# Later placement of the GpSimd output sums in the full attention's query-block loop

A Trainium2 kernel in raw Bass, reviewed for correctness before it was run.

## The reference

~~~python
import math
import jax, jax.numpy as jnp
from jax import lax
import numpy as np
D_MODEL = 1024
BATCH = 1
SEQ = 1024
DEPTH = 1
ML_H = 4
ML_HD = D_MODEL // 8
ML_W = ML_H * ML_HD
ML_CONV = 4
ML_CHUNK = 64
ATT_H = 8
ATT_KV = 2
ATT_HD = 64
ATT_W = ATT_H * ATT_HD
WINDOW = 128
ATT_BLOCK = WINDOW
ROPE_THETA = 10000.0
MIX_W = ML_W + ATT_W
IN_COLS = 4 * ML_W + 2 * ML_H + ATT_W + 2 * ATT_KV * ATT_HD
D_FF = 2816
FFN_CONV = 3
N_MOD = 6
RMS_EPS = 1e-6
def rms_norm(x, g):
    xf = x.astype(jnp.float32)
    y = xf * lax.rsqrt(jnp.mean(xf * xf, axis=-1, keepdims=True) + RMS_EPS)
    return (y * g.astype(jnp.float32)).astype(x.dtype)
def causal_dwconv(x, w, b):
    k_len, ch = w.shape
    y = lax.conv_general_dilated(
        x, w[:, None, :].astype(x.dtype), window_strides=(1,),
        padding=((k_len - 1, 0),), dimension_numbers=("NWC", "WIO", "NWC"),
        feature_group_count=ch)
    return y + b.astype(x.dtype)
def rope(x, pos):
    half = x.shape[-1] // 2
    inv = ROPE_THETA ** (-jnp.arange(half, dtype=jnp.float32) / half)
    ang = pos.astype(jnp.float32)[:, None] * inv[None, :]
    cos = jnp.cos(ang)[None, :, None, :]
    sin = jnp.sin(ang)[None, :, None, :]
    xf = x.astype(jnp.float32)
    x1, x2 = xf[..., :half], xf[..., half:]
    return jnp.concatenate([x1 * cos - x2 * sin, x2 * cos + x1 * sin], axis=-1)
def sliding_window_attention(q, k, v, sinks):
    B, S, H, D = q.shape
    G = k.shape[2]
    R = H // G
    nb = S // ATT_BLOCK
    qb = q.reshape(B, nb, ATT_BLOCK, G, R, D)
    kb = k.reshape(B, nb, ATT_BLOCK, G, D)
    vb = v.reshape(B, nb, ATT_BLOCK, G, D)
    pad = ((0, 0), (1, 0), (0, 0), (0, 0), (0, 0))
    kband = jnp.concatenate([jnp.pad(kb, pad)[:, :-1], kb], axis=2)
    vband = jnp.concatenate([jnp.pad(vb, pad)[:, :-1], vb], axis=2)
    s = jnp.einsum('bnqgrd,bnkgd->bngrqk', qb, kband) * (1.0 / math.sqrt(D))
    qi = jnp.arange(ATT_BLOCK)[:, None] + ATT_BLOCK
    kj = jnp.arange(2 * ATT_BLOCK)[None, :]
    rel = qi - kj
    band = (rel >= 0) & (rel < WINDOW)
    kpos = jnp.arange(nb)[:, None, None] * ATT_BLOCK + kj[None] - ATT_BLOCK
    valid = band[None] & (kpos >= 0)
    s = jnp.where(valid[None, :, None, None], s, -jnp.inf)
    sk = sinks.astype(jnp.float32).reshape(G, R)[None, None, :, :, None, None]
    m = jnp.maximum(jnp.max(s, axis=-1, keepdims=True), sk)
    p = jnp.exp(s - m)
    denom = jnp.sum(p, axis=-1, keepdims=True) + jnp.exp(sk - m)
    p = p / denom
    o = jnp.einsum('bngrqk,bnkgd->bnqgrd', p, vband)
    return o.reshape(B, S, H, D)
def mlstm_chunkwise(q, k, v, i_pre, logf):
    B, S, H, D = q.shape
    L = ML_CHUNK
    nc = S // L
    to_c = lambda t: t.reshape(B, nc, L, H, D).transpose(1, 0, 3, 2, 4)
    to_cg = lambda t: t.reshape(B, nc, L, H).transpose(1, 0, 3, 2)
    causal = jnp.tril(jnp.ones((L, L), dtype=bool))
    def step(carry, xs):
        C, n, m = carry
        qc, kc, vc, ic, fc = xs
        b = jnp.cumsum(fc, axis=-1)
        dmat = jnp.where(causal, b[..., :, None] - b[..., None, :] + ic[..., None, :], -jnp.inf)
        m_inter = b + m[..., None]
        m_t = jnp.maximum(m_inter, jnp.max(dmat, axis=-1))
        w_inter = jnp.exp(m_inter - m_t)
        sqk = jnp.einsum('bhtd,bhsd->bhts', qc, kc) * jnp.exp(dmat - m_t[..., None])
        num = jnp.einsum('bhts,bhsd->bhtd', sqk, vc) + \
            w_inter[..., None] * jnp.einsum('bhvk,bhtk->bhtv', C, qc)
        den = jnp.sum(sqk, axis=-1) + w_inter * jnp.einsum('bhk,bhtk->bht', n, qc)
        h = num / jnp.maximum(jnp.abs(den), jnp.exp(-m_t))[..., None]
        b_last = b[..., -1]
        g = b_last[..., None] - b + ic
        m_new = jnp.maximum(b_last + m, jnp.max(g, axis=-1))
        decay = jnp.exp(b_last + m - m_new)
        ws = jnp.exp(g - m_new[..., None])
        C_new = decay[..., None, None] * C + jnp.einsum('bhsv,bhsk->bhvk', vc * ws[..., None], kc)
        n_new = decay[..., None] * n + jnp.einsum('bhs,bhsk->bhk', ws, kc)
        return (C_new, n_new, m_new), h
    init = (jnp.zeros((B, H, D, D), jnp.float32), jnp.zeros((B, H, D), jnp.float32),
            jnp.zeros((B, H), jnp.float32))
    _, hs = lax.scan(step, init, (to_c(q), to_c(k), to_c(v), to_cg(i_pre), to_cg(logf)))
    return hs.transpose(1, 0, 3, 2, 4).reshape(B, S, H, D)
def token_mixer(h, w_in, ml_conv_w, ml_conv_b, ml_i_b, ml_f_b, ml_norm_g,
                attn_sinks, attn_norm_g, w_out):
    B, S, _ = h.shape
    proj = h @ w_in
    cuts = [2 * ML_W, 3 * ML_W, 4 * ML_W, 4 * ML_W + 2 * ML_H, 4 * ML_W + 2 * ML_H + ATT_W]
    qk_ml, v_ml, o_ml, gates, q_at, kv_at = jnp.split(proj, cuts, axis=-1)
    qk_ml = jax.nn.silu(causal_dwconv(qk_ml, ml_conv_w, ml_conv_b)).astype(jnp.float32)
    q_ml = qk_ml[..., :ML_W].reshape(B, S, ML_H, ML_HD)
    k_ml = qk_ml[..., ML_W:].reshape(B, S, ML_H, ML_HD) * (1.0 / math.sqrt(ML_HD))
    v_ml = v_ml.astype(jnp.float32).reshape(B, S, ML_H, ML_HD)
    gates = gates.astype(jnp.float32)
    i_pre = gates[..., :ML_H] + ml_i_b.astype(jnp.float32)
    logf = jax.nn.log_sigmoid(gates[..., ML_H:] + ml_f_b.astype(jnp.float32))
    h_ml = mlstm_chunkwise(q_ml, k_ml, v_ml, i_pre, logf)
    h_ml = rms_norm(h_ml, ml_norm_g)
    h_ml = h_ml * jax.nn.sigmoid(o_ml.astype(jnp.float32).reshape(B, S, ML_H, ML_HD))
    h_ml = h_ml.reshape(B, S, ML_W).astype(h.dtype)
    pos = jnp.arange(S)
    q_at = rope(q_at.reshape(B, S, ATT_H, ATT_HD), pos)
    k_at = rope(kv_at[..., :ATT_KV * ATT_HD].reshape(B, S, ATT_KV, ATT_HD), pos)
    v_at = kv_at[..., ATT_KV * ATT_HD:].astype(jnp.float32).reshape(B, S, ATT_KV, ATT_HD)
    o_at = sliding_window_attention(q_at, k_at, v_at, attn_sinks).reshape(B, S, ATT_W)
    o_at = rms_norm(o_at, attn_norm_g).astype(h.dtype)
    return jnp.concatenate([h_ml, o_at], axis=-1) @ w_out
def conv_ffn(h, w_up, conv_w, conv_b, w_down):
    u = causal_dwconv(h @ w_up, conv_w, conv_b)
    g, val = u[..., :D_FF], u[..., D_FF:]
    return (jax.nn.gelu(g, approximate=True) * val) @ w_down
def first_inputs(seed: int = 0) -> dict:
    key = jax.random.key(seed)
    ks = jax.random.split(key, 24)
    f32 = jnp.float32
    nrm = lambda k, shp, s: jax.random.normal(k, shp, f32) * s
    gain = lambda k, shp: 1.0 + 0.05 * jax.random.normal(k, shp, f32)
    L = DEPTH
    f_bias = jnp.linspace(3.0, 6.0, ML_H, dtype=f32)[None, :] + nrm(ks[7], (L, ML_H), 0.1)
    return {
        "x": nrm(ks[0], (BATCH, SEQ, D_MODEL), 1.0),
        "c": nrm(ks[1], (BATCH, D_MODEL), 1.0),
        "w_ada": nrm(ks[2], (L, D_MODEL, N_MOD * D_MODEL), 0.5 * D_MODEL ** -0.5),
        "b_ada": nrm(ks[3], (L, N_MOD * D_MODEL), 0.02),
        "pre_mix_g": gain(ks[4], (L, D_MODEL)),
        "w_in": nrm(ks[5], (L, D_MODEL, IN_COLS), D_MODEL ** -0.5),
        "ml_conv_w": nrm(ks[6], (L, ML_CONV, 2 * ML_W), ML_CONV ** -0.5),
        "ml_conv_b": nrm(ks[8], (L, 2 * ML_W), 0.02),
        "ml_i_b": nrm(ks[9], (L, ML_H), 0.1),
        "ml_f_b": f_bias,
        "ml_norm_g": gain(ks[10], (L, ML_H, ML_HD)),
        "attn_sinks": nrm(ks[11], (L, ATT_H), 1.0),
        "attn_norm_g": gain(ks[12], (L, ATT_W)),
        "w_out": nrm(ks[13], (L, MIX_W, D_MODEL), MIX_W ** -0.5),
        "post_mix_g": gain(ks[14], (L, D_MODEL)),
        "pre_ffn_g": gain(ks[15], (L, D_MODEL)),
        "w_up": nrm(ks[16], (L, D_MODEL, 2 * D_FF), D_MODEL ** -0.5),
        "ffn_conv_w": nrm(ks[17], (L, FFN_CONV, 2 * D_FF), FFN_CONV ** -0.5),
        "ffn_conv_b": nrm(ks[18], (L, 2 * D_FF), 0.02),
        "w_down": nrm(ks[19], (L, D_FF, D_MODEL), D_FF ** -0.5),
        "post_ffn_g": gain(ks[20], (L, D_MODEL)),
    }
def first_block(x, c, w_ada, b_ada, pre_mix_g, w_in, ml_conv_w, ml_conv_b, ml_i_b,
              ml_f_b, ml_norm_g, attn_sinks, attn_norm_g, w_out, post_mix_g,
              pre_ffn_g, w_up, ffn_conv_w, ffn_conv_b, w_down, post_ffn_g):
    c_act = jax.nn.silu(c)
    for l in range(DEPTH):
        mod = c_act @ w_ada[l] + b_ada[l]
        sh1, sc1, g1, sh2, sc2, g2 = [t[:, None, :] for t in jnp.split(mod, N_MOD, axis=-1)]
        h = rms_norm(x, pre_mix_g[l]) * (1.0 + sc1) + sh1
        y = token_mixer(h, w_in[l], ml_conv_w[l], ml_conv_b[l], ml_i_b[l], ml_f_b[l],
                        ml_norm_g[l], attn_sinks[l], attn_norm_g[l], w_out[l])
        x = x + g1 * rms_norm(y, post_mix_g[l])
        h = rms_norm(x, pre_ffn_g[l]) * (1.0 + sc2) + sh2
        y = conv_ffn(h, w_up[l], ffn_conv_w[l], ffn_conv_b[l], w_down[l])
        x = x + g2 * rms_norm(y, post_ffn_g[l])
    return x
HEAD_DIM = 64
N_Q_HEADS = 8
N_KV_HEADS = 2
Q_PER_KV = N_Q_HEADS // N_KV_HEADS
ATTN_WIDTH = N_Q_HEADS * HEAD_DIM
KV_WIDTH = N_KV_HEADS * HEAD_DIM
ROPE_PAIRS = HEAD_DIM // 4
Q_BLOCK = 128
POOL_WINDOWS = (2, 4, 8, 16)
N_POOL_GROUPS = len(POOL_WINDOWS)
POOL_WIDTH = D_MODEL - ATTN_WIDTH
POOL_GROUP_DIM = POOL_WIDTH // N_POOL_GROUPS
MIX_WIDTH = ATTN_WIDTH + POOL_WIDTH
IN_WIDTH = ATTN_WIDTH + 2 * KV_WIDTH + POOL_WIDTH
D_FF_2 = ((8 * D_MODEL // 3 + 255) // 256) * 256
GRID_W = 64
EPS = 1e-6
def rmsnorm(x, g):
    xf = x.astype(jnp.float32)
    y = xf * lax.rsqrt(jnp.mean(xf * xf, axis=-1, keepdims=True) + EPS)
    return (y * g.astype(jnp.float32)).astype(x.dtype)
def rope_1d(x, ang):
    xf = x.astype(jnp.float32)
    x1, x2 = jnp.split(xf, 2, axis=-1)
    c = jnp.cos(ang)[None, :, None, :]
    s = jnp.sin(ang)[None, :, None, :]
    return jnp.concatenate([x1 * c - x2 * s, x2 * c + x1 * s], axis=-1).astype(x.dtype)
def axial_rope(x, ang_row, ang_col):
    xr, xc = jnp.split(x, 2, axis=-1)
    return jnp.concatenate([rope_1d(xr, ang_row), rope_1d(xc, ang_col)], axis=-1)
def attention_mixer(q, k, v, q_g, k_g, ang_row, ang_col):
    B, S, _ = q.shape
    q = q.reshape(B, S, N_Q_HEADS, HEAD_DIM)
    k = k.reshape(B, S, N_KV_HEADS, HEAD_DIM)
    v = v.reshape(B, S, N_KV_HEADS, HEAD_DIM)
    q = axial_rope(rmsnorm(q, q_g), ang_row, ang_col)
    k = axial_rope(rmsnorm(k, k_g), ang_row, ang_col)
    n_blk = S // Q_BLOCK
    qb = q.reshape(B, n_blk, Q_BLOCK, N_KV_HEADS, Q_PER_KV, HEAD_DIM).transpose(1, 0, 2, 3, 4, 5)
    scale = HEAD_DIM ** -0.5
    def block(qblk):
        s = jnp.einsum('bqkgd,bskd->bkgqs', qblk, k).astype(jnp.float32) * scale
        p = jax.nn.softmax(s, axis=-1)
        return jnp.einsum('bkgqs,bskd->bqkgd', p.astype(v.dtype), v)
    o = lax.map(block, qb)
    return o.transpose(1, 0, 2, 3, 4, 5).reshape(B, S, ATTN_WIDTH)
def pool_mixer(u, pool_w, pool_b, pool_scale):
    B, S, _ = u.shape
    ug = u.reshape(B, S, N_POOL_GROUPS, POOL_GROUP_DIM)
    uf = ug.astype(jnp.float32)
    csum = jnp.concatenate([jnp.zeros_like(uf[:, :1]), jnp.cumsum(uf, axis=1)], axis=1)
    t = jnp.arange(S)
    pooled = []
    for g, w in enumerate(POOL_WINDOWS):
        lo = jnp.clip(t - w // 2, 0, S)
        hi = jnp.clip(t - w // 2 + w, 0, S)
        cnt = (hi - lo).astype(jnp.float32)[None, :, None]
        cg = csum[:, :, g, :]
        mean = (cg[:, hi] - cg[:, lo]) / cnt
        pooled.append(mean - uf[:, :, g, :])
    pooled = jnp.stack(pooled, axis=1).astype(u.dtype)
    y = jnp.einsum('bgsc,gcd->bsgd', pooled, pool_w) + pool_b[None, None]
    return y.reshape(B, S, POOL_WIDTH) * pool_scale
def second_inputs(seed: int = 0) -> dict:
    key = jax.random.key(seed)
    ks = jax.random.split(key, 14)
    f32 = jnp.float32
    def nrm(k, shape, fan_in):
        return jax.random.normal(k, shape, f32) * fan_in ** -0.5
    def gain(k, shape):
        return 1.0 + 0.05 * jax.random.normal(k, shape, f32)
    res_scale = (2 * DEPTH) ** -0.5
    return {
        "x": jax.random.normal(ks[0], (BATCH, SEQ, D_MODEL), f32),
        "norm1_g": gain(ks[1], (DEPTH, D_MODEL)),
        "w_in": nrm(ks[2], (DEPTH, D_MODEL, IN_WIDTH), D_MODEL),
        "q_norm_g": gain(ks[3], (DEPTH, HEAD_DIM)),
        "k_norm_g": gain(ks[4], (DEPTH, HEAD_DIM)),
        "pool_w": nrm(ks[5], (DEPTH, N_POOL_GROUPS, POOL_GROUP_DIM, POOL_GROUP_DIM), POOL_GROUP_DIM),
        "pool_b": 0.02 * jax.random.normal(ks[6], (DEPTH, N_POOL_GROUPS, POOL_GROUP_DIM), f32),
        "pool_scale": gain(ks[7], (DEPTH, POOL_WIDTH)),
        "w_out": nrm(ks[8], (DEPTH, MIX_WIDTH, D_MODEL), MIX_WIDTH) * res_scale,
        "norm2_g": gain(ks[9], (DEPTH, D_MODEL)),
        "w_gate": nrm(ks[10], (DEPTH, D_MODEL, D_FF_2), D_MODEL),
        "w_up": nrm(ks[11], (DEPTH, D_MODEL, D_FF_2), D_MODEL),
        "w_down": nrm(ks[12], (DEPTH, D_FF_2, D_MODEL), D_FF_2) * res_scale,
    }
def second_block(x, norm1_g, w_in, q_norm_g, k_norm_g, pool_w, pool_b, pool_scale,
              w_out, norm2_g, w_gate, w_up, w_down):
    B, S, _ = x.shape
    rows = S // GRID_W
    row = jnp.repeat(jnp.arange(rows), GRID_W).astype(jnp.float32)
    col = (jnp.arange(S) % GRID_W).astype(jnp.float32)
    inv_freq = ROPE_THETA ** (-jnp.arange(ROPE_PAIRS, dtype=jnp.float32) / ROPE_PAIRS)
    ang_row = row[:, None] * inv_freq[None, :]
    ang_col = col[:, None] * inv_freq[None, :]
    splits = [ATTN_WIDTH, ATTN_WIDTH + KV_WIDTH, ATTN_WIDTH + 2 * KV_WIDTH]
    for l in range(DEPTH):
        h = rmsnorm(x, norm1_g[l])
        proj = h @ w_in[l]
        q, k, v, u = jnp.split(proj, splits, axis=-1)
        a = attention_mixer(q, k, v, q_norm_g[l], k_norm_g[l], ang_row, ang_col)
        p = pool_mixer(u, pool_w[l], pool_b[l], pool_scale[l])
        x = x + jnp.concatenate([a, p], axis=-1) @ w_out[l]
        h = rmsnorm(x, norm2_g[l])
        x = x + (jax.nn.silu(h @ w_gate[l]) * (h @ w_up[l])) @ w_down[l]
    return x
def setup_inputs(seed=0):
    out = dict(first_inputs(seed))
    for name, value in second_inputs(seed + 1).items():
        if name != "x":
            out[name + "_2"] = value
    return out
def reference(
    x, c, w_ada, b_ada, pre_mix_g, w_in, ml_conv_w, ml_conv_b, ml_i_b, ml_f_b, ml_norm_g,
    attn_sinks, attn_norm_g, w_out, post_mix_g, pre_ffn_g, w_up, ffn_conv_w, ffn_conv_b, w_down,
    post_ffn_g, norm1_g_2, w_in_2, q_norm_g_2, k_norm_g_2, pool_w_2, pool_b_2, pool_scale_2,
    w_out_2, norm2_g_2, w_gate_2, w_up_2, w_down_2,
):
    x = first_block(
        x, c, w_ada, b_ada, pre_mix_g, w_in, ml_conv_w, ml_conv_b, ml_i_b, ml_f_b, ml_norm_g,
        attn_sinks, attn_norm_g, w_out, post_mix_g, pre_ffn_g, w_up, ffn_conv_w, ffn_conv_b,
        w_down, post_ffn_g,
    )
    return second_block(
        x, norm1_g_2, w_in_2, q_norm_g_2, k_norm_g_2, pool_w_2, pool_b_2, pool_scale_2, w_out_2,
        norm2_g_2, w_gate_2, w_up_2, w_down_2,
    )
_drawn_inputs = setup_inputs
def setup_inputs(seed=0):
    import zlib
    import numpy as np
    out = dict(_drawn_inputs(seed))
    spreads = {}
    factors = {'pre_mix_g': 3.751,
     'ml_conv_b': 8.0,
     'ml_i_b': 200.0,
     'ml_norm_g': 7.46,
     'attn_sinks': 8.0,
     'attn_norm_g': 4.042,
     'post_mix_g': 3.787,
     'pre_ffn_g': 2.773,
     'ffn_conv_b': 6.994,
     'post_ffn_g': 3.962,
     'norm1_g_2': 2.774,
     'q_norm_g_2': 8.0,
     'k_norm_g_2': 8.0,
     'pool_b_2': 6.442,
     'pool_scale_2': 3.127,
     'norm2_g_2': 7.709}
    for name, (base, spread) in spreads.items():
        noise = np.random.default_rng([zlib.crc32(name.encode()), seed]).standard_normal(out[name].shape)
        drawn = base * np.exp(spread * noise) if base else spread * noise
        out[name] = __import__('jax').numpy.asarray(drawn.astype(out[name].dtype))
    for name, factor in factors.items():
        out[name] = (out[name] * factor).astype(out[name].dtype)
    return out
~~~

## The kernel before

This version passed the check below.

Parts that the change does not touch are left out, as marked.

~~~python
import math
from contextlib import ExitStack
import concourse.bass as bass
from concourse import mybir
F32 = mybir.dt.float32
F32R = mybir.dt.float32r
ALU = mybir.AluOpType
ACT = mybir.ActivationFunctionType
AX = mybir.AxisListType
P = 128
D = 1024
T = 1024
DK = D // P
NB = T // P
HALF = 512
FF = 2816
FT = FF // P
ML_H = 4
ML_W = ML_H * P
GATE_COL = 4 * ML_W
EPS = 1e-6
NEG = -1e30
SC = 0.125
RING = 4
RAW = 2
AHEAD = 2
T_IN = 0
N_IN = 22
T_OUT = T_IN + N_IN
T_FF = T_OUT + DK
# ... lines 31 to 34 left out
N_TILES = T_FF2 + 4
PAR_ROWS = [
# ... lines 37 to 42 left out
PAR = {}
# ... lines 44 to 47 left out
class At:
# ... lines 49 to 52 left out
    def val(self, mul=1, add=0):
        return self.off * mul + add if self.i is None else self.i * (self.per * mul) + (self.off * mul + add)
    def half(self, mul=1, add=0):
        return At(self.off // 2, self.i, self.per // 2).val(mul, add)
# ... lines 57 to 79 left out
def block_kernel(nc, a, out):
    ctx = ExitStack()
    with ctx:
        def sb(name, shape, dt=F32):
            return ctx.enter_context(nc.sbuf_tensor(name, shape, dt))
        sems, cleared = {}, []
        def sem(name):
            if name not in sems:
                sems[name] = cleared.pop() if cleared else ctx.enter_context(nc.semaphore(name))
# ... lines 89 to 108 left out
        with nc.sbuf_tensor("selF", [P, ML_H, P], F32) as select_rows, nc.sbuf_tensor("bandR", [P, 2, 2 * P], F32R) as bandR, \
             nc.sbuf_tensor("gateR", [P, 2, DK, 64], F32R) as gateR, nc.sbuf_tensor("gateF", [P, DK, 64], F32) as gateF:
# ... lines 111 to 114 left out
        with nc.sbuf_tensor("row_hi", [P, RING * D], F32) as row_hi:
            pass
        whi = sb("whi", [P, RING, D], F32R)
        with nc.sbuf_tensor("row_lo", [P, RING * D], F32) as row_lo:
            pass
        wlo = sb("wlo", [P, RING, D], F32R)
        with nc.sbuf_tensor("chunk_work", [P, DK * T], F32) as chunk_work:
            pass
        hhi = sb("hhi", [P, DK, T], F32R)
        with nc.sbuf_tensor("lead_work", [P, DK * T], F32) as lead_work:
# ... lines 125 to 127 left out
        FREE_KB = 71
        ATT_KB = 6
        with nc.sbuf_tensor("arena_lead", [P, (FREE_KB - 32 - ATT_KB) * 256], F32), \
             nc.sbuf_tensor("query_operand", [P, ATT_KB * 256], F32R) as att_r, \
             nc.sbuf_tensor("hid_hi", [P, 4, T], F32R) as hidhi, \
             nc.sbuf_tensor("hid_lo", [P, 4, T], F32R) as hidlo:
            pass
        with nc.sbuf_tensor("sum_hi", [P, DK, T], F32R) as sum_hi, nc.sbuf_tensor("sum_lo", [P, DK, T], F32R) as sum_lo:
# ... lines 136 to 145 left out
        ps = [ctx.enter_context(nc.psum_tensor(f"ps{i}", [P, T], F32)) for i in range(4)]
        up, down = ps[0:2], ps[2:4]
        quad = [up[0], up[1], down[0], down[1]]
        x_park = nc.dram_tensor("x_park", (P, DK, T), F32, kind="Internal").ap()
        spill = nc.dram_tensor("spill", (P, 6, T), F32, kind="Internal").ap()
        q_parts = nc.dram_tensor("query_parts", (P, NB, 4, 2, P), F32, kind="Internal").ap()
# ... lines 152 to 304 left out
        ADA_FIRST = 2
# ... lines 306 to 318 left out
        LN_EXP = "natural_log_exp_and_others"
        def coef_col(c, k):
            return coef[:, 8 * c + k:8 * c + k + 1]
        class Norm:
            def __init__(self, name, src, gain, shift, y=None, y_gain=None, x_in=None, x_back=None, given=None, park=True):
# ... lines 324 to 329 left out
                self.op_hi, self.op_lo = sem(name + "_hi"), sem(name + "_lo")
                self.rounds = 2 if y is not None else 1
                self.sums = [given] if y is None else [given, up[0][:, :]]
                self.rstd = [cbuf[:, 2, :], cbuf[:, 3, :]]
            def sp(self, sp):
                if self.park:
                    if self.y is not None:
                        sp.wait_ge(self.x_sum, DK)
                    sp.dma_start(x_park, self.src).then_inc(self.parked, 16)
# ... lines 339 to 342 left out
            def act(self, act):
# ... lines 344 to 353 left out
                for k in range(DK):
                    act.wait_ge(self.scaled, last * DK + k + 1)
                    if self.shift is None:
                        ins = nc.scalar.activation(hhi[:, k, :], cbuf[:, k % 2, :], ACT.Copy)
                    else:
# ... lines 359 to 369 left out
            def dve(self, dve):
                src, y, last = self.src, self.y, self.rounds - 1
                if y is not None:
                    dve.wait_ge(self.rstd_done, 1)
                    for k in range(DK + 1):
# ... lines 375 to 385 left out
                for k in range(DK + 1):
# ... lines 387 to 392 left out
                    if k >= 1:
                        j = k - 1
                        dve.wait_ge(self.op_hi, j + 1)
                        if self.shift is None:
                            ins = nc.vector.tensor_tensor(hlo[:, j, :], cbuf[:, j % 2, :],
                                                          hhi[:, j, :].bitcast(F32), ALU.subtract)
# ... lines 399 to 406 left out
        with nc.Block("setup") as block:
            @block.gpsimd
            def _(pool):
                ch = Chain(pool, s_pool, pool_n)
                for m in (par_in, identF, onesF, pairF, rotA, rotB, causal, selF, band):
                    ch.step(nc.gpsimd.memset(m[tuple([slice(None)] * len(m.shape))], 1.0 if m is onesF else 0.0))
                ch.step(nc.gpsimd.memset(eps, EPS))
                ch.wait()
# ... lines 415 to 558 left out
        class HalfNorm:
            def __init__(self, name, src, gain, shift, full, y=None, y_gain=None, x_in=None, x_back=None,
                         scaled_y=None, keep=None, back_parts=1):
                self.scaled_y, self.keep, self.back_parts = scaled_y, keep, back_parts
                self.shifted = sem(name + "_shifted") if keep is not None and shift is not None else None
                self.src, self.gain, self.shift, self.full = src, gain, shift, full
                self.y, self.y_gain, self.x_in, self.x_back = y, y_gain, x_in, x_back
                self.rounds = 2 if y is not None else 1
                self.squared = [sem(f"{name}_squares{r}") for r in range(self.rounds)]
                self.added = [sem(f"{name}_squares_added{r}") for r in range(self.rounds)]
# ... lines 569 to 575 left out
            def operand(self, k, tok):
                return cbuf[:, k % 2, tok] if self.keep is None else self.keep[:, k, tok]
            def sums(self, r, h):
                return up[r][:, half(h)]
# ... lines 580 to 651 left out
            def dve_operands(self, dve, h, ks):
                tok, n0 = half(h), h * DK
                for k in ks:
                    if k == 0:
                        dve.wait_ge(self.rstd_done[-1], h + 1)
                    if k < DK:
                        if k >= 2 and self.keep is None:
                            dve.wait_ge(self.op_lo, n0 + k - 1)
                        nc.vector.scalar_tensor_tensor(out=self.operand(k, tok), in0=self.src[:, k, tok], scalar=self.gain(k),
                                                       in1=self.rstd(self.rounds - 1, h), op0=ALU.mult,
                                                       op1=ALU.mult).then_inc(self.scaled, 1)
                    if k >= 1:
                        j = k - 1
                        dve.wait_ge(self.op_hi, n0 + j + 1)
                        if self.shift is None or self.shifted:
                            ins = nc.vector.tensor_tensor(hlo[:, j, tok], self.operand(j, tok),
                                                          hhi[:, j, tok].bitcast(F32), ALU.subtract)
# ... lines 669 to 673 left out
            def act_operands(self, act, h, ks):
                tok = half(h)
                for k in ks:
                    act.wait_ge(self.scaled, h * DK + k + 1)
                    if self.shifted:
                        nc.scalar.activation(self.operand(k, tok), self.operand(k, tok), ACT.Identity, bias=self.shift(k))\
                          .then_inc(self.shifted, 1)
                        act.wait_ge(self.shifted, h * DK + k + 1)
                    if self.shift is None or self.shifted:
                        ins = nc.scalar.activation(hhi[:, k, tok], self.operand(k, tok), ACT.Copy)
                    else:
# ... lines 685 to 727 left out
        LATE = len(late_row)
# ... lines 729 to 732 left out
        LATE_FROM = 8
# ... lines 734 to 739 left out
        rows_dram = nc.dram_tensor("gate_rows", (ML_H, T), F32, kind="Internal").ap()
        gains_dram = nc.dram_tensor("gain_rows", (ML_H, T), F32, kind="Internal").ap()
        gains_stored = sem("gain_rows_stored")
        KEY_SCALE = math.log(float(P) ** -0.5)
# ... lines 744 to 756 left out
        ROPED = (0, 2, 3, 4, 5)
# ... lines 758 to 767 left out
        EXP_FROM = 18
# ... lines 769 to 1037 left out
        VA = P + 1
# ... lines 1039 to 1051 left out
        THREE = 3 * VA
# ... lines 1053 to 1069 left out
        c_turned, c_tokens, c_weights, c_values, c_gain = (
            sem("chunk_" + x) for x in ("turned", "tokens", "weights", "values", "gains"))
        c_main, c_update, c_out = (sem("chunk_" + x) for x in ("outputs", "update", "out_turned"))
        c_state, c_zero, c_last, c_den, c_sq, c_log, c_rstd, c_scaled, c_done, c_gained = (
            sem("chunk_" + x) for x in ("state", "ones", "last_head", "den", "squares", "logs", "rstd", "scaled",
# ... lines 1075 to 1164 left out
        def chunk_pe(pe, keys):
# ... lines 1166 to 1176 left out
            def update(c):
# ... lines 1178 to 1185 left out
                mm.then_inc(c_update, 1)
            def outputs(c):
                pe.wait_ge(c_weights, c + 1)
                pe.wait_ge(c_tokens, c + 1)
# ... lines 1190 to 1217 left out
            for c in range(NB):
                outputs(c)
                if c >= 2:
                    turn_back(c - 2)
# ... lines 1222 to 1305 left out
        def attention(name, full, stage, ka, va, mix=None, following=None):
# ... lines 1307 to 1330 left out
            st = sb(name + "_stats", [P, 2, 24])
            units = 4 if full else 1
            per_n = 2 * units
            names = ["keys", "klo", "zeros", "vturned", "vhi", "vlo", "scores", "neg_max", "exp", "recip", "scaled",
                     "turned", "p_hi", "p_lo", "pv", "out"]
            names += ["out_copy"] if full else ["stat", "sum", "band", "sinks", "sink_arg"]
            S = {x: sem(f"{name}_{x}") for x in names}
# ... lines 1338 to 1350 left out
                def pool_zeros(self, pool):
                    nc.gpsimd.memset(klo[64:128, :, :].bitcast(F32), 0.0).then_inc(S["zeros"], 1)
                    pool.wait_ge(S["zeros"], 1)
                def pool_key(self, pool, g):
                    pool.wait_ge(S["keys"], 2 * g + 2)
                    nc.gpsimd.tensor_tensor(klo[0:64, g, pad:kn], ka[64 * g:64 * g + 64, :],
                                            khh[64 * g:64 * g + 64, g, pad:kn].bitcast(F32), ALU.subtract).then_inc(S["klo"], 1)
                    pool.wait_ge(S["klo"], g + 1)
                def dve_pads(self, dve):
                    nc.vector.memset(klo[0:64, :, 0:P].bitcast(F32), 0.0)
                    nc.vector.memset(khh[:, :, 0:P].bitcast(F32), 0.0)
                    nc.vector.memset(vall[:, 0, :, :].bitcast(F32), 0.0)
                def dve_keys(self, dve, g):
                    dve.wait_ge(S["keys"], 2 * g + 2)
                    k_, hi = ka[64 * g:64 * g + 64, :], khh[64 * g:64 * g + 64, g, pad:kn].bitcast(F32)
                    if full:
                        ins = nc.vector.scalar_tensor_tensor(out=klo[0:64, g, pad:kn], in0=k_, scalar=SC, in1=hi,
                                                             op0=ALU.mult, op1=ALU.subtract)
                    else:
                        ins = nc.vector.tensor_tensor(klo[0:64, g, pad:kn], k_, hi, ALU.subtract)
                    ins.then_inc(S["klo"], 1)
                def dve_values(self, dve):
                    dve.wait_ge(S["vhi"], 1)
                    nc.vector.tensor_tensor(vall[:, pad // P:, :, 0:64], self.turned(),
                                            vall[:, pad // P:, :, 64:128].bitcast(F32), ALU.subtract).then_inc(S["vlo"], 1)
                def pe(self, pe):
                    for c in range(NB):
                        mm = nc.tensor.transpose(down[0][:, c * P:(c + 1) * P], va[:, c * P:(c + 1) * P], identF[:, :])
                    mm.then_inc(S["vturned"], 1)
            lead = stage(Keys())
            ps_t = down[0]
            ps_o = [down[1][:, 0:512], down[1][:, 512:1024] if full else down[1][:, 0:512]]
            def query_blocks(eng, ahead, body):
                ahead()
                body(At(0), True)
                with eng.Fori(0, 3 if full else 2) as i:
                    body(At(1, i, 2), True)
                    body(At(2, i, 2), True)
                if not full:
                    body(At(5), True)
                    body(At(6), True)
                body(At(7), False)
            def mixing(n, at):
                return not full and n.i is None and n.off == at
            def norm(n, e):
                return (n, e) if e < per_n else (n + 1, e - per_n)
            def unit(n, e):
                return At(n.off * per_n + e, n.i, n.per * per_n)
            def group(n, e):
                return At(n.off * 2 + e // units, n.i, n.per * 2)
            def ge(eng, s, at, add=0):
                if at.off + add > 0:
                    eng.wait_ge(s, at.val(add=add))
            def tokens(n):
                return bass.ds(n.val(P), P)
            def closes(e):
                return e % units == units - 1
            def half_of(pt, e, h):
                if full:
                    return pt.rearrange("p k (r q) -> p k r q", q=P)[:, 4 * h:4 * h + 4, e % 4, :]
                return pt[:, h, :]
            def half_src(h):
                v = ps_t[:, h * HALF:(h + 1) * HALF]
                return v.rearrange("p (k q) -> p k q", q=P) if full else v
            def gr_before(n, e):
                if e > 0:
                    return group(n, e - 1) if closes(e - 1) else None
                return None if n.off == 0 and n.i is None else group(n, 0) + (-1)
            def group_under(n, e):
                if not full:
                    return gr_before(n, e)
                if e < units and n.off == 0 and n.i is None:
                    return None
                return group(n, e) + (-1)
            def gr_closed(n, e):
                if not full:
                    return gr_before(n, e)
                return group_under(n, e) if closes(e) else None
            def side(gr):
                return (gr.off % 2) if full else 0
            parts = 4 if full else 1
            first_block = At(0)
            with nc.Block(name) as block:
                def gpsimd_program(pool):
                    def band(n):
                        ge(pool, S["pv"], At(2 * n.off, n.i, 2 * n.per), -2)
                        nc.gpsimd.tensor_copy(vband[n.off % 2],
                                              lflat[:, bass.ds(n.val(256, o), 512)]).then_inc(S["band"], 1)
                    def outputs(n, gr, g):
                        pool.wait_ge(S["out_copy"], gr.val(add=1))
                        for half in range(2):
                            o_, t_ = (v[0:64, :].rearrange("p (j s t) -> p j s t", s=2, t=P)[:, :, half, :] for v in (osum, otmp))
                            ins = nc.gpsimd.tensor_tensor(qa[64 * half:64 * half + 64, 2 * g:2 * g + 2, tokens(n)],
                                                          o_, t_, ALU.add)
                        ins.then_inc(S["out"], 1)
                        pool.wait_ge(S["out"], gr.val(add=1))
                    def ahead():
                        lead.pool(pool)
                        if not full:
                            pool.wait_ge(S["vlo"], 1)
                            band(At(0))
                            mix.pool_high(pool, 0)
                    def body(n, more):
                        for e in range(per_n):
                            u, sl = unit(n, e), e % 2
                            pool.wait_ge(S["recip"], u.val(add=1))
                            q = 1 if full else 4
                            p = prob[sl].rearrange("p (r k) -> p r k", k=T // q)
                            nc.gpsimd.tensor_tensor(p, p, st[:, sl, 16:16 + q].unsqueeze(2).to_broadcast([P, q, T // q]),
                                                    ALU.mult).then_inc(S["scaled"], 1)
                            if mixing(n, 0):
                                mix.pool_high(pool, 1 + e)
                            if mixing(n, 5) and e == 0:
                                pool.wait_ge(S["out"], NB)
                            if mixing(n, 5) or mixing(n, 6):
                                mix.pool_square(pool, 2 * (n.off - 5) + e)
                            if mixing(n, 6) and e == 0:
                                mix.pool_add(pool, 0)
                            if mixing(n, 7) and e == 0:
                                mix.pool_add(pool, 1)
                            gr = gr_closed(n, e)
                            if gr is not None and full:
                                outputs(n if e >= units else n + (-1), gr, 1 - e // units)
                        if not full and more:
                            band(n + 1)
                        if not full and not more:
                            clear(pool, used_up)
                    query_blocks(pool, ahead, body)
                    if full:
                        outputs(At(NB - 1), group(At(NB - 1), per_n - 1), 1)
                        lead.pool_last(pool)
                        following.pool(pool)
                if full:
                    block.gpsimd(gpsimd_program)
                q_in = [[sem(f"{name}_queries{j}_{b}") for b in range(2)] for j in range(parts)]
                @block.sync
                def _(sp):
                    def fetch(n):
                        q = qsts[n.off % 2].rearrange("p j s t -> p (j s t)").bitcast(F32)
                        w = 1024 // parts
                        src = q_parts[:, bass.ds(n.val(), 1), :, :, :].rearrange("p n j s t -> p (n j s t)")
                        ge(sp, S["scores"], unit(n, 0), -per_n)
                        if n.off == 1:
                            sp.wait_ge(S["scores"], 1)
                        for j in range(parts):
                            if full and n.off == 0 and n.i is None:
                                lead.sp_query(sp, j)
                            sp.dma_start(q[:, j * w:(j + 1) * w], src[:, j * w:(j + 1) * w]).then_inc(q_in[j][n.off % 2], 16)
                    def body(n, more):
                        if more:
                            fetch(n + 1)
                    if full:
                        lead.sp(sp)
                        query_blocks(sp, lambda: fetch(first_block), body)
                        following.sp(sp)
                    else:
                        lead.sp(sp, lambda: fetch(first_block))
                        query_blocks(sp, lambda: None, body)
                @block.scalar
                def _(act):
                    def exponentials(n, e):
                        n, e = norm(n, e)
                        u, sl = unit(n, e), e % 2
                        act.wait_ge(S["neg_max"], u.val(add=1))
                        ge(act, S["turned"], At(2 * u.off, u.i, 2 * u.per), -2)
                        if full:
                            nc.scalar.activation(prob[sl], up[sl][:, :], ACT.Exp, bias=st[:, sl, 4:5],
                                                 accum_out=st[:, sl, 8:9]).then_inc(S["exp"], 1)
                        else:
                            for r in range(4):
                                nc.scalar.activation(prob[sl][:, r * wk:(r + 1) * wk], up[sl][:, r * wk:(r + 1) * wk],
                                                     ACT.Exp, scale=SC, bias=st[:, sl, 4 + r:5 + r],
                                                     accum_out=st[:, sl, 8 + r:9 + r])
                            act.wait_ge(S["sink_arg"], u.val(add=1))
                            nc.scalar.activation(st[:, sl, 12:16], st[:, sl, 12:16], ACT.Exp).then_inc(S["exp"], 1)
                    def ahead():
                        lead.act(act)
                        exponentials(At(0), 0)
                    def body(n, more):
                        for e in range(per_n):
                            if full and n.off == 0 and n.i is None:
                                lead.act_unit(act, e)
                            if e + 1 < per_n or more:
                                exponentials(n, e + 1)
                            u, gr = unit(n, e), group(n, e)
                            if mixing(n, 7) and e == 1:
                                mix.act_first_root(act)
                            if e % units == 0:
                                ge(act, S["pv"], gr, -1)
                            for h in range(2):
                                act.wait_ge(S["turned"], u.val(2, h + 1))
                                nc.scalar.activation(half_of(pths[(e // units) % 2], e, h), half_src(h),
                                                     ACT.Copy).then_inc(S["p_hi"], 1)
                            gr = gr_closed(n, e)
                            if gr is not None and full:
                                copy_out(gr)
                            elif gr is not None:
                                take_out(n if e else n + (-1), gr, ((e - 1) // units) % 2)
                        if not more and full:
                            mix.act_early(act)
                            copy_out(group(n, per_n - 1))
                        elif not more:
                            take_out(n, group(n, per_n - 1), 1)
                    def take_out(n, gr, g):
                        act.wait_ge(S["pv"], gr.val(add=1))
                        for half in range(2):
                            o_ = ps_o[side(gr)][0:64, :].rearrange("p (j s t) -> p j s t", s=2, t=P)[:, :, half, :]
                            ins = nc.scalar.activation(qa[64 * half:64 * half + 64, 2 * g:2 * g + 2, tokens(n)], o_,
                                                       ACT.Copy)
                        ins.then_inc(S["out"], 1)
                    def copy_out(gr):
                        act.wait_ge(S["pv"], gr.val(add=1))
                        ge(act, S["out"], gr)
                        nc.scalar.activation(otmp[0:64, :], ps_o[side(gr)][64:128, :], ACT.Copy)
                        nc.scalar.activation(osum[0:64, :], ps_o[side(gr)][0:64, :], ACT.Copy).then_inc(S["out_copy"], 1)
                    query_blocks(act, ahead, body)
                    if full:
                        following.act(act)
                if not full:
                    block.gpsimd(gpsimd_program)
                @block.tensor
                def _(pe):
                    def scores(n, e, first=False):
                        n, e = norm(n, e)
                        u = unit(n, e)
                        if full and e % 2 == 0 or e == 0:
                            pe.wait_ge(q_in[e // 2][n.off % 2], n.half(16, 16))
                        ge(pe, S["exp"], u, -1)
                        acc, q = up[e % 2], qsts[n.off % 2]
                        if full:
                            g, h = e // 4, e
                            for hf in range(2):
                                ks = slice(hf * HALF, (hf + 1) * HALF)
                                nc.tensor.matmul(acc[:, ks], q[:, h // 2, h % 2, :], khh[:, g, ks], start=True, stop=False)
                                mm = nc.tensor.matmul(acc[:, ks], q[:, h // 2, h % 2, :], klo[:, g, ks], start=False,
                                                      stop=True)
                        else:
                            mask = 0 if n.off == 0 and n.i is None else 1
                            keys = bass.ds(n.val(P), 2 * P)
                            for pr in range(2):
                                nc.tensor.matmul(acc[:, pr * HALF:(pr + 1) * HALF], identR[:, :],
                                                 bandR[:, mask:mask + 1, :].to_broadcast([P, 2, 2 * P]),
                                                 start=True, stop=False, skip_group_check=True)
                                for r in (2 * pr, 2 * pr + 1):
                                    h = 4 * e + r
                                    o_ = acc[:, r * wk:(r + 1) * wk]
                                    nc.tensor.matmul(o_, q[:, h // 2, h % 2, :], khh[:, e, keys], start=False,
                                                     stop=False, skip_group_check=True)
                                    mm = nc.tensor.matmul(o_, q[:, h // 2, h % 2, :], klo[:, e, keys], start=False,
                                                          stop=(r % 2 == 1), skip_group_check=True)
                        mm.then_inc(S["scores"], 1)
                    def turn(n, e):
                        u, sl = unit(n, e), e % 2
                        pe.wait_ge(S["scaled"], u.val(add=1))
                        for h in range(2):
# ... lines 1606 to 1611 left out
                            mm.then_inc(S["turned"], 1)
                    def values(gr, g, last, keys=range(nkc)):
                        if keys[0] == 0:
                            pe.wait_ge(S["p_lo"], last.val(2, 2))
                            ge(pe, S["out"], gr, -1 if full else 0)
                        if not full:
                            pe.wait_ge(S["band"], gr.half(1, 1))
                        o_ = ps_o[side(gr)]
                        for k in keys:
                            if full:
# ... lines 1622 to 1626 left out
                            else:
                                v = vband[(gr.off // 2) % 2][:, (2 * k + g) * P:(2 * k + g + 1) * P]
                                v_lo, v_hi = v[:, 0:64], v[:, 64:128]
                                nc.tensor.matmul(o_[0:64, :], v_hi, pths[g][:, k, :], start=(k == 0), stop=False)
# ... lines 1631 to 1647 left out
                    def body(n, more):
                        for e in range(per_n):
                            if full and n.off == 0 and n.i is None:
                                if e == 2:
                                    pe.wait_ge(S["klo"], 2)
                                if e == units:
                                    pe.wait_ge(pooling.biased, 3)
                            if e + 2 < per_n or more:
                                scores(n, e + 2)
                            if mixing(n, 7) and e == 1:
# ... lines 1658 to 1661 left out
                            turn(n, e)
                            if full and n.off == 0 and n.i is None:
                                lead.pe_unit(pe, e)
                            if group_under(n, e) is not None:
                                if full:
                                    part = e % units
                                    values(group_under(n, e), 1 - e // units, unit(n, e) + (-1),
                                           range(2 * part, 2 * part + 2))
                                else:
                                    values(gr_before(n, e), ((e - 1) // units) % 2, unit(n, e) + (-1))
                        if not more and not full:
                            mix.pe_tile(pe, 1)
                        if not more:
                            values(group(n, per_n - 1), 1, unit(n, per_n - 1))
                    query_blocks(pe, ahead, body)
                    if full:
                        following.pe(pe)
                @block.vector
                def _(dve):
# ... lines 1681 to 1707 left out
                    def split_probs(n, e):
                        u = unit(n, e)
                        i = (e // units) % 2
                        for h in range(2):
                            dve.wait_ge(S["p_hi"], u.val(2, h + 1))
# ... lines 1713 to 1729 left out
                    def body(n, more):
                        for e in range(per_n):
                            if full and n.off == 0 and n.i is None:
                                lead.dve_unit(dve, e)
                            if e + 1 < per_n or more:
                                reciprocals(*norm(n, e + 1))
                            if e + 2 < per_n or more:
                                maxima(n, e + 2)
                            split_probs(n, e)
# ... lines 1739 to 1781 left out
        class Mix:
# ... lines 1783 to 1796 left out
            def pool_high(self, pool, j):
                nc.gpsimd.tensor_copy(hhi[:, j, :], self.tile(j)).then_inc(self.op_hi, 1)
# ... lines 1799 to 1847 left out
            def act(self, act):
# ... lines 1849 to 1851 left out
                nc.scalar.activation(hhi[:, 3, :], self.tile(3), ACT.Copy).then_inc(self.op_hi, 1)
# ... lines 1853 to 1861 left out
            def low(self, dve, j):
                dve.wait_ge(self.op_hi, j + 1)
                nc.vector.tensor_tensor(hlo[:, j, :], self.tile(j), hhi[:, j, :].bitcast(F32), ALU.subtract)\
# ... lines 1865 to 1993 left out
        class SplitFeedForward:
            PAIRS = FT
            Q = FT // 2
            SUM_AT = {1: 2, 2: 3, 4: 1, 6: 4}
            T_AT = {1: (0, 0), 3: (0, 1), 2: (4, 1), 4: (4, 0)}
            T_OF = {1: 2, 2: 3, 4: 1, 5: 4}
            T_SPLITS = [(i, k) for k in range(4) for i in (1, 3, 2)] + [(4, k) for k in range(4)]
            DOWN = (("11", None, None, 0), ("12", None, None, 1), ("22", None, None, 6), ("sum", None, None, 4),
                    ("21", "11", ALU.subtract, 5), ("21", "22", ALU.add, 3), ("12", "sum", ALU.subtract, 2))
            UNITS = 7 * Q
            SUMS_FROM = 4 * Q
            X_PARTS = ((0, 1), (4, 1), (4, 0), (0, 0))
            X_UNITS = (12, 14, 16, 18) + tuple(range(3 * Q + 1, 3 * Q + 9)) + (45, 47, 49, 51)
            BEHIND = (3, 7, 7, 7, 7, 4)
            IN_LAST = {3: (0, 1), 4: (2, 3), 5: (4,), 6: (5, 6)}
            COL1 = 1
            FIRST = tuple(range(7))
            def __init__(self, name, base, y, lead, norm, gate_w, val_w, v0, down_w, finish):
# ... lines 2012 to 2017 left out
                self.hid_blocks = nc.dram_tensor(name + "_blocks", (7, self.Q, P, HALF), F32, kind="Internal").ap()
                self.down_sums = nc.dram_tensor(name + "_sums", (self.Q, P, HALF), F32, kind="Internal").ap()
# ... lines 2020 to 2099 left out
            def store_hidden(self, sp, q):
                F = self.F
# ... lines 2102 to 2109 left out
            def store_hidden_sums(self, sp, q):
                F = self.F
# ... lines 2112 to 2140 left out
            def sp(self, sp):
                F = self.F
# ... lines 2143 to 2261 left out
            def pe(self, pe):
                F = self.F
# ... lines 2264 to 2302 left out
            def act_second_gate(self, act, j):
                F = self.F
# ... lines 2305 to 2420 left out
            def dve_ended(self, dve, i):
                F = self.F
# ... lines 2423 to 2516 left out
            def pool_operands(self, pool, k):
                F = self.F
# ... lines 2519 to 2542 left out
            def pool(self, pool):
                F = self.F
# ... lines 2545 to 2567 left out
        band_park = nc.dram_tensor("band_park", (P, 2, 2 * P), F32, kind="Internal").ap()
        class ConvFeedForward(SplitFeedForward):
            COL1 = 0
            FIRST = (0, 3, 6, 1, 2, 4, 5)
            TAIL = ("x_in", "tap0", "step0", "conv0", "tap", "step", "conv", "gelu", "prod", "band")
# ... lines 2573 to 2613 left out
            def sp(self, sp):
                F = self.F
# ... lines 2616 to 2947 left out
            def dve_ended(self, dve, i):
                F = self.F
# ... lines 2950 to 3011 left out
        PADT = T + 16
# ... lines 3013 to 3018 left out
        class Pooling:
# ... lines 3020 to 3035 left out
            def sums(self, pool, g, n):
# ... lines 3037 to 3041 left out
                for lv in range(g + 1):
                    d = 1 << lv
                    span -= d
                    self.link(pool, nc.gpsimd.tensor_tensor(nxt[:, 0:span], cur[:, 0:span], cur[:, d:d + span], ALU.add))
                    cur, nxt = nxt, (two if nxt is one else one)
                return cur[:, 8 - (1 << g):8 - (1 << g) + T], nxt[:, 0:T - 16]
            def ends(self, pool, g, s):
# ... lines 3049 to 3286 left out
        class Operands:
# ... lines 3288 to 3292 left out
            def hi(self, act, j):
# ... lines 3294 to 3297 left out
                nc.scalar.activation(hhi[:, j, :], self.tile(j), ACT.Copy).then_inc(self.op_hi, 1)
            def low(self, dve, j):
                dve.wait_ge(self.op_hi, self.order.index(j) + 1)
                nc.vector.tensor_tensor(hlo[:, j, :], self.tile(j), hhi[:, j, :].bitcast(F32), ALU.subtract)\
# ... lines 3302 to 3435 left out
        class Output:
            EARLY, LATE = range(NB // 2, NB), range(NB // 2)
# ... lines 3438 to 3505 left out
_INS = ["x", "c", "w_ada", "b_ada", "pre_mix_g", "w_in", "ml_conv_w", "ml_conv_b", "ml_i_b", "ml_f_b", "ml_norm_g",
# ... lines 3507 to 3509 left out
def position_tables():
# ... lines 3511 to 3515 left out
    one = _np.tile(ang1, (4, 1))
# ... lines 3517 to 3519 left out
    two = _np.tile(_np.concatenate([row, row, col, col]), (2, 1))
# ... lines 3521 to 3526 left out
def kernel(**inputs):
# ... lines 3528 to 3534 left out
    for name, v in given.items():
        arrays[f"in_{name}"] = v
        args[name] = nc.dram_tensor(f"in_{name}", v.shape, mybir.dt.from_np(v.dtype), kind="ExternalInput").ap()
    out = nc.dram_tensor("out", (1, T, D), F32, kind="ExternalOutput").ap()
# ... lines 3539 to 3542 left out
~~~

## The change

In the full attention, GpSimd adds the two 64-partition halves that ScalarE has copied out of PSUM and writes the head outputs into `qa`. The change moves each of these sums of blocks 0 to 6 two units later in GpSimd's program: both groups of block n-1 are summed during block n, after the scalings of units 1 and 5. The last block's two groups are summed after the loop. By then ScalarE has already copied the group out, so GpSimd should not stall in front of the next softmax scaling.

~~~diff
--- before.py
+++ after.py
@@ -1467,18 +1467,18 @@
                             if mixing(n, 6) and e == 0:
                                 mix.pool_add(pool, 0)
                             if mixing(n, 7) and e == 0:
                                 mix.pool_add(pool, 1)
-                            gr = gr_closed(n, e)
-                            if gr is not None and full:
-                                outputs(n if e >= units else n + (-1), gr, 1 - e // units)
+                            if full and e % units == 1 and not (n.off == 0 and n.i is None):
+                                outputs(n + (-1), group(n, 0) + (-2 if e < units else -1), e // units)
                         if not full and more:
                             band(n + 1)
                         if not full and not more:
                             clear(pool, used_up)
                     query_blocks(pool, ahead, body)
                     if full:
-                        outputs(At(NB - 1), group(At(NB - 1), per_n - 1), 1)
+                        for e in (0, units):
+                            outputs(At(NB - 1), group(At(NB - 1), e), e // units)
                         lead.pool_last(pool)
                         following.pool(pool)
                 if full:
                     block.gpsimd(gpsimd_program)
~~~

## The check

The check is the build for the chip, then a run in the instruction-level simulator with its race detector on. The run must end, and the outputs must be finite and agree with the reference within bounds. The ways it can end:

A. it passes
B. a data race: two accesses to the same memory (SBUF, PSUM or DRAM) that nothing orders, a PSUM bank conflict among them
C. a semaphore race: a wait that different increments can meet, or an increment or clear that is not ordered with a wait and can change what the wait sees
D. deadlock or hang: instructions wait on each other for ever, whether the build finds the cycle, the simulator stops, or the run times out
E. NaN or inf turns up in an output or on the way
F. wrong values: finite, but they differ from the reference by more than the check allows
G. a read of memory that was never written or still holds another tile's data, or an access out of bounds
H. the build refuses the kernel: no space, an operand or instruction that the hardware rules do not allow, or a check of the builder such as low-precision accumulation
I. the chip stops the program with an error

## The review, before the run

**Which groups are summed.** In full mode `units` is 4 and `per_n` is 8, so `group(n, e)` is 2n + e//4 and there are 16 groups. The old code summed group 2n-1 after unit 3 of block n, group 2n after unit 7, and group 15 at the end. The new code sums group 2n-2 after unit 1 and group 2n-1 after unit 5, for n = 1..7. That covers groups 0..13, and the tail adds 14 and 15. Each group appears once and in ascending order, so `S["out"]` still equals the number of finished groups and ends at 16.

**Indices in the loop.** For n = `At(1, i, 2)`, `group(n, 0)` is `At(2, i, 4)`. Adding -2 or -1 gives groups 4i and 4i+1, so the waits are 4i+1 and 4i+2, with tokens from 256i. For `At(2, i, 2)` the groups are 4i+2 and 4i+3, with tokens from 256i+128. For `At(7)` they are 12 and 13 with block 6. The head index `e // units` is 0 for even groups and 1 for odd ones, which matches the slices of `qa`. The guard excludes only the literal `At(0)`, so loop blocks are not skipped.

**`osum` and `otmp`.** There is one copy of each. ScalarE rewrites them after `ge(act, S["out"], gr)`, and GpSimd reads them after `pool.wait_ge(S["out_copy"], gr.val(add=1))`. Both directions remain explicit.

**Deadlock, ScalarE against GpSimd.** `copy_out(2n-1)` follows ScalarE's unit (n,3) and needs the sum of 2n-2. GpSimd now does that sum after scaling (n,1). Turning (n,3) already required scaling (n,3), which is later in GpSimd's program. `copy_out(2n)` needs the sum of 2n-1, which comes after scaling (n,5) and before scaling (n,7).

In the other direction, GpSimd reaches the sum of 2n-2 after `recip` of (n,1). That needs the exponential of (n,1), which ScalarE issues after `copy_out(2n-2)` in block n-1. The sum of 2n-1 sits behind the exponential of (n,5), which ScalarE issues after `copy_out(2n-1)`. No cycle appears.

**Deadlock, TensorE.** `values` of group 2n starts at unit 4 and needs `out` >= 2n-1, reached after scaling (n,1). Group 15 needs `out` >= 14, reached after scaling (7,5). At the tail, `copy_out(15)` needs 15 sums. GpSimd's group 14 needs only `copy_out(14)`, which ScalarE finished at unit 7. `mix.act_early(act)` sits between the two copies. The count 15 becomes available right after scaling (7,7), exactly as before, so a hidden wait there sees no change.

**PSUM reuse, the least trusted place.** `ge` skips a wait when `at.off + add` is not positive. For `At(1, i, 4)` with add -1 this drops the `out` wait of group 4i+1 on every trip. That group overwrites `ps_o[1]`, last read by `copy_out(4i-1)`, so the order must come from elsewhere, and moving the sums could have broken it.

It holds. GpSimd waits `out_copy` >= 4i inside block 2i after unit 5, before it issues the scaling of (2i+1, 0). TensorE's `turn` waits for that scaling before `values` starts. A sum placed in block 2i+1 would have lost this route, but group 4i-1 is still summed in block 2i. The other groups after group 0 keep their explicit wait.

**`qa`.** The writes go to the same slices and only move later, so earlier readers of the queries are no less protected. Consumers that count `S["out"]` see the same meaning for each value.

**`prob` and `st`.** Dropping GpSimd's earlier `out_copy` stall removes no needed order. Scaling waits `recip`, and the next exponential into the slot waits `turned`, which follows `scaled`.

**Other paths.** In the windowed attention `full` is false, and the old line did nothing there either. Shapes, dtypes and arithmetic are unchanged. The hidden `following` and `lead` stages remain a small doubt.

A 0.93, B 0.02, C 0.01, D 0.02, E 0.002, F 0.01, G 0.003, H 0.004, I 0.001

Forecast: A

## The result

The version failed with a data race.

~~~text
RaceCondition: Serialization hazard (Pool instruction with Q7 core 4 writing SBUF partitions 64-79 then Pool instruction with Q7 core 0 writing SBUF partitions 64-79): the earlier instruction is Pool instruction #336 and engine Pool is only synchronized with Pool instructions through #334 when the current instruction issues; two Q7 cores both reading, or both writing, the same 16 SBUF partitions at the same time can corrupt data and hang the Pool engine (seen on trn2 hardware). Make the Pool engine wait for the earlier instruction's completion before it issues the current one.
Earlier instruction:
I-5114 :  PL TensorTensor wait:S[attn_p_lo]>=R[Pool_tmp_5111] out=[dt.float32@cbuf_set+1024:[[4096, 128], [1, 1024]]] in=[dt.float32@cbuf_set+1024:[[4096, 128], [1, 1024]], dt.float32@attn2_stats_set+40:[[48, 128], [1, 1], [0, 1024]]] op=AluOpType.mult  update:S[attn_p_hi]++1
Current instruction:
I-5129 :  PL TensorTensor out=[dt.float32@arena_set:R[Pool_tmp_5134][[18176, 64], [1024, 2], [1, 128]]] in=[dt.float32@cbuf_set+2688:[[4096, 64], [256, 2], [1, 128]], dt.float32@cbuf_set+2176:[[4096, 64], [256, 2], [1, 128]]] op=AluOpType.add  update:S[attn_neg_max]++1
~~~

## The repair

A later version passed the same check. Against the failing version:

~~~diff
--- before.py
+++ after.py
@@ -1463,25 +1463,27 @@
                             if mixing(n, 5) and e == 0:
                                 pool.wait_ge(S["out"], NB)
                             if mixing(n, 5) or mixing(n, 6):
                                 mix.pool_square(pool, 2 * (n.off - 5) + e)
                             if mixing(n, 6) and e == 0:
                                 mix.pool_add(pool, 0)
                             if mixing(n, 7) and e == 0:
                                 mix.pool_add(pool, 1)
                             if full and e % units == 1 and not (n.off == 0 and n.i is None):
+                                pool.wait_ge(S["scaled"], u.val(add=1))
                                 outputs(n + (-1), group(n, 0) + (-2 if e < units else -1), e // units)
                         if not full and more:
                             band(n + 1)
                         if not full and not more:
                             clear(pool, used_up)
                     query_blocks(pool, ahead, body)
                     if full:
+                        pool.wait_ge(S["scaled"], NB * per_n)
                         for e in (0, units):
                             outputs(At(NB - 1), group(At(NB - 1), e), e // units)
                         lead.pool_last(pool)
                         following.pool(pool)
                 if full:
                     block.gpsimd(gpsimd_program)
                 q_in = [[sem(f"{name}_queries{j}_{b}") for b in range(2)] for j in range(parts)]
                 @block.sync
                 def _(sp):
~~~

## Which parts matter

Each of these was run through the same check:

- only the part of the repair at lines 1472 to 1472 (from `outputs(n + (-1), group(n, 0) + (-2 if e < units else -1), e // units)`) of the failing version: passed the check
- only the part of the repair at lines 1479 to 1479 (from `for e in (0, units):`) of the failing version: failed with a data race, as before

## Why

**What collided.** The two instructions touch different bytes. The earlier one is the scaling, the `op=AluOpType.mult` over 128 partitions of `prob`. The current one is an addition from `outputs`.

The semaphore names in the message belong to reused handles (`cleared.pop()`). By position in the code, `attn_p_hi` stands for `S["scaled"]` and `attn_neg_max` for `S["out"]`.

The addition carries the increment, and `ins.then_inc(S["out"], 1)` follows the `half` loop, so it is `half` = 1. It reads `v[0:64, :]` and writes `qa[64 * half:64 * half + 64, ...]`, which is partitions 64 to 127. The message has core 0 writing partitions 64-79, so the core that holds input partitions 0 to 15 writes 64 partitions higher. In the scaling, core 4 writes those same partitions.

If core 0 finishes its share early, it can begin the addition while core 4 is still writing the scaling's output. The `half` = 0 addition stays within its own cores' partitions.

**Why the old order was safe.** The old code summed group 2n-1 directly after scaling (n,3). ScalarE issues `copy_out(2n-1)` in unit (n,3), after `act.wait_ge(S["turned"], u.val(2, h + 1))`. TensorE turns that unit only after `pe.wait_ge(S["scaled"], u.val(add=1))`.

GpSimd's wait on `S["out_copy"]` therefore also proved that scaling (n,3) was complete. Group 2n after unit 7 works in the same way. No line stated this order; it came from the stall that the change removed.

**Why the new order is not.** The new code sums group 2n-2 after scaling (n,1). Its copy was issued in unit (n-1,7), so the wait proves scalings only through (n-1,7). Scalings (n,0) and (n,1) remain unproven.

The `recip` wait reaches no further as far as the printed code shows. The exponential of unit u waits for `turned` >= 2u-2, which means units through u-2. The sum of 2n-1 after scaling (n,5) is alike: its copy proves only (n,3).

This agrees with the message. If #336 is the scaling just issued and #335 the one before it, #334 is the scaling two units back. The operand `attn2_stats_set+40` is 24 + 16, which is slot 1 and hence an odd `e`.

**The repair.** The line that cures it is `pool.wait_ge(S["scaled"], u.val(add=1))` before `outputs` in the loop. `scaled` rises once per unit, so the count u+1 is reached exactly when the scaling just issued is complete. This is real ordering, not a silenced check. Alone, this part passed.

The tail wait `pool.wait_ge(S["scaled"], NB * per_n)` is not needed for the check. Alone, it failed as before.

The code explains why it is not needed. The tail first sums group 14, whose copy ScalarE issues in unit (7,7) after waiting for that unit's `turned`. So `out_copy` >= 15 already implies the last scaling is done. The tail wait only states that explicitly.

The opposite side was guarded throughout: `pool.wait_ge(S["out"], gr.val(add=1))` closes each sum before the next scaling.

**Not settled.** Both instructions use registers, the earlier one in its wait and the current one in its output, so the block is inside the `Fori` loop. The message does not tell the trip, nor whether `e` was 1 or 5. How much of the intended saving remains with the added wait is not shown.

## On a chip

Harm on a chip is possible: the tool message says that two Q7 cores writing the same 16 partitions at once can corrupt data and hang the Pool engine, and that this was seen on trn2 hardware. The Trainium skill, page "GPSIMD Engine Reference", supports the premise that consecutive Pool instructions do not hold the cores back from each other, though its own example is a stale read. No chip run of this kernel is shown.

## The review in hindsight

The step that went wrong is "Dropping GpSimd's earlier `out_copy` stall removes no needed order." It was justified only by the bytes of `prob` and `st` and by waits on other engines. It assumed that two GpSimd instructions in program order, on different buffers, need nothing between them.

The review already held the decisive fact. It wrote that "Turning (n,3) already required scaling (n,3)", but used this only to rule out a deadlock. Read the other way, it says that the old `out_copy` wait proved the neighbouring scaling complete. Its check that TensorE's route survives for group 4i-1 used the same kind of reasoning for PSUM, but it was never applied to GpSimd against itself.

Two printed lines pointed at the hazard. The sum reads `v[0:64, :]` and writes `qa[64 * half:64 * half + 64, ...]`, so for `half` = 1 the cores write outside their own partitions. And `pool.wait_ge(S["out"], gr.val(add=1))` makes GpSimd wait for its own sum, with no matching wait before it. Counting which scaling `out_copy` proves at units 1 and 5 would have left the two latest uncovered. B received 0.02.

## What to carry to other kernels

When a wait on another engine is moved, work out what it proved about the waiting engine's own earlier instructions, not only about the buffer it names. On GpSimd, program order does not keep the eight cores in step. Where an instruction reads partitions of one core and writes those of another, check that every earlier GpSimd instruction in which a different core reads the same 16 partitions that it reads, or writes the same 16 partitions that it writes, is known to be complete when it issues, and that it is itself complete before a later one of that kind issues, even when no bytes overlap. Here one wait in the loop, on the semaphore that every scaling raises, was enough for the check.
